# A change to a kernel

A Trainium2 kernel in raw Bass. Each change is traced through the code before it is run; then its result is given, and at the end why.

## The inputs

From the reference program:

~~~python
D_MODEL = 1024
BATCH = 1
SEQ = 512
DEPTH = 1
CHUNK = 64
MIX_WIDTH = D_MODEL
GM_WIDTH = MIX_WIDTH // 2
GM_BLOCK = 128
GM_GROUPS = 4
GM_CH = GM_WIDTH // GM_GROUPS
MLA_HEADS = 8
QK_NOPE = 64
QK_ROPE = 32
QK_DIM = QK_NOPE + QK_ROPE
V_DIM = 64
MLA_WIDTH = MLA_HEADS * V_DIM
Q_LORA = 384
KV_LORA = 256
ROPE_THETA = 10000.0
Q_BLOCK = 128
IN_COLS = 2 * GM_WIDTH + Q_LORA + KV_LORA + QK_ROPE
N_EXPERTS = 64
TOP_K = 8
N_GROUPS = 8
TOPK_GROUPS = 4
EXPERT_FF = 256
SHARED_FF = 256
ROUTED_SCALE = 2.5
EXPERT_BLOCK = 8
EPS = 1e-6
kernel_name = "hybrid_gmlp_mla_moe_adaln_trunk"
_drawn_inputs = setup_inputs
def setup_inputs(seed: int = 0) -> dict:
    key = jax.random.key(seed)
    ks = jax.random.split(key, 32)
    L, D = DEPTH, D_MODEL
    def nrm(k, shape, scale):
        return jax.random.normal(k, shape, dtype=jnp.float32) * scale
    def gain(k, shape):
        return 1.0 + 0.02 * jax.random.normal(k, shape, dtype=jnp.float32)
    offset = jax.random.randint(ks[2], (BATCH, 1), 0, 256, dtype=jnp.int32) * CHUNK
    positions = offset + jnp.arange(SEQ, dtype=jnp.int32)[None, :]
    return {
        "x": nrm(ks[0], (BATCH, SEQ, D), 1.0),
        "c": nrm(ks[1], (BATCH, D), 1.0),
        "positions": positions,
        "norm_mix_g": gain(ks[3], (L, D)),
        "norm_ffn_g": gain(ks[4], (L, D)),
        "w_ada": nrm(ks[5], (L, D, 6 * D), 0.5 * D ** -0.5),
        "b_ada": nrm(ks[6], (L, 6 * D), 0.02),
        "w_in": nrm(ks[7], (L, D, IN_COLS), D ** -0.5),
        "gm_ln_g": gain(ks[8], (L, GM_GROUPS, GM_CH)),
        "gm_ln_b": nrm(ks[9], (L, GM_GROUPS, GM_CH), 0.02),
        "gm_ws": nrm(ks[10], (L, GM_GROUPS, GM_BLOCK, GM_BLOCK), GM_BLOCK ** -0.5),
        "gm_bs": gain(ks[11], (L, GM_GROUPS, GM_BLOCK)),
        "q_a_g": gain(ks[12], (L, Q_LORA)),
        "w_q_up": nrm(ks[13], (L, Q_LORA, MLA_HEADS * QK_DIM), Q_LORA ** -0.5),
        "kv_a_g": gain(ks[14], (L, KV_LORA)),
        "w_kv_up": nrm(ks[15], (L, KV_LORA, MLA_HEADS * (QK_NOPE + V_DIM)), KV_LORA ** -0.5),
        "q_norm_g": gain(ks[16], (L, QK_DIM)),
        "k_norm_g": gain(ks[17], (L, QK_DIM)),
        "out_norm_g": gain(ks[18], (L, MIX_WIDTH)),
        "w_out": nrm(ks[19], (L, MIX_WIDTH, D), MIX_WIDTH ** -0.5),
        "w_router": nrm(ks[20], (L, D, N_EXPERTS), D ** -0.5),
        "router_bias": nrm(ks[21], (L, N_EXPERTS), 0.01),
        "w_exp_gate": nrm(ks[22], (L, N_EXPERTS, D, EXPERT_FF), D ** -0.5),
        "w_exp_up": nrm(ks[23], (L, N_EXPERTS, D, EXPERT_FF), D ** -0.5),
        "w_exp_down": nrm(ks[24], (L, N_EXPERTS, EXPERT_FF, D), EXPERT_FF ** -0.5),
        "w_sh_gate": nrm(ks[25], (L, D, SHARED_FF), D ** -0.5),
        "w_sh_up": nrm(ks[26], (L, D, SHARED_FF), D ** -0.5),
        "w_sh_down": nrm(ks[27], (L, SHARED_FF, D), SHARED_FF ** -0.5),
    }
def setup_inputs(seed=0):
    import zlib
    import numpy as np
    out = dict(_drawn_inputs(seed))
    spreads = {}
    factors = {'norm_mix_g': 4.232,
     'gm_ln_g': 27.906,
     'gm_ln_b': 32.392,
     'gm_bs': 23.117,
     'q_a_g': 8.0,
     'kv_a_g': 4.703,
     'q_norm_g': 5.923,
     'k_norm_g': 8.0,
     'out_norm_g': 3.948,
     'norm_ffn_g': 2.926}
    for name, (base, spread) in spreads.items():
        noise = np.random.default_rng([zlib.crc32(name.encode()), seed]).standard_normal(out[name].shape)
        drawn = base * np.exp(spread * noise) if base else spread * noise
        out[name] = __import__('jax').numpy.asarray(drawn.astype(out[name].dtype))
    for name, factor in factors.items():
        out[name] = (out[name] * factor).astype(out[name].dtype)
    return out
~~~

## The kernel

This version passes the check below. Parts that the changes do not touch are left out, as marked.

~~~python
from contextlib import ExitStack
import numpy as np
import concourse.bass as bass
from concourse import mybir
F32 = mybir.dt.float32
F32R = mybir.dt.float32r
I32 = mybir.dt.int32
ALU = mybir.AluOpType
ACT = mybir.ActivationFunctionType
AX = mybir.AxisListType
P = 128
KB = 1024
# ... lines 13 to 25 left out
def trunk_kernel(nc, a, out):
    S, D = a["x"].shape[1:]
    T = S // P
    C = D // P
    GW = a["gm_ln_g"].shape[1] * a["gm_ln_g"].shape[2]
    GG, GB = a["gm_ws"].shape[1:3]
    QL, KL = a["q_a_g"].shape[1], a["kv_a_g"].shape[1]
    QC, KC = QL // P, KL // P
    QD = a["q_norm_g"].shape[1]
    H = a["w_q_up"].shape[2] // QD
    KVD = a["w_kv_up"].shape[2] // H
# ... lines 37 to 39 left out
    RH = ROPE // 2
    IN = a["w_in"].shape[2]
    LAT = IN - 2 * GW
    NE, _, FF = a["w_exp_gate"].shape[1:]
    FC = FF // P
# ... lines 45 to 53 stand in the diff
    inv_freq = (1.0 / (np.float32(ROPE_THETA) ** (np.arange(0, ROPE, 2, dtype=np.float32) / np.float32(ROPE)))).astype(np.float32)
    h2_dram = nc.dram_tensor("h2_rows", [S, D + NE], F32).ap()
    out_rows = out.rearrange("b s d -> (b s) d")
    with ExitStack() as ctx:
# ... lines 58 to 60 left out
        def at(name, kb, shape, dt=F32):
            return nc.alloc_sbuf_tensor_at(name, shape, dt, offset=base + int(kb * KB))
        def sem(name):
            return ctx.enter_context(nc.semaphore(name))
# ... lines 65 to 80 stand in the diff
        w_q = at("w_q_sb", 126, [P, QC, H * QD])
        w_kv = at("w_kv_sb", 135, [P, KC, H * KVD])
        q = at("q_sb", 96, [P, T, H, QD])
        k = at("k_sb", 108, [P, T, H, QD])
# ... lines 85 to 111 left out
        gffn = at("gffn", 124, [P, D])
# ... lines 113 to 135 left out
        HC = C // 2
# ... lines 137 to 163 left out
        place = [186.0]
        def small(name, shape, dt=F32):
            t = at(name, place[0], shape, dt)
            place[0] += -(-int(np.prod(shape[1:])) // 8) / 32
            assert place[0] <= 207, name
            return t
        ident = small("ident", [P, P])
        ones = small("ones", [P, P])
# ... lines 172 to 175 left out
        part = small("part", [P, 1])
        backward = small("backward", [P, T])
        epsc = small("epsc", [P, 1])
# ... lines 179 to 186 stand in the diff
        latss = small("latss", [P, T, 2])
        qkss = small("qkss", [P, 2, T, H])
        oss = small("oss", [P, T, 2])
        xeT_high.append(at("xeT_high1", place[0], [P, C, P], F32R))
        xeT_low.append(at("xeT_low1", place[0] + 4, [P, C, P], F32R))
        ln_g = small("ln_g", [P, GW])
        ln_b = small("ln_b", [P, GW])
        ws_raw = small("ws_raw", [P, GG, GB])
        lsq = at("lsq", place[0], [P, QL])
        ws_low = small("ws_low", [P, GG, GB])
        bsT = small("bsT", [P, GG])
        qa_g = small("qa_g", [P, QC])
        kva_g = small("kva_g", [P, KC])
        qn_g = small("qn_g", [P, QD])
        kn_g = small("kn_g", [P, QD])
# ... lines 202 to 205 left out
        ang = small("ang", [P, T, RH])
        turns = small("turns", [P, T, RH])
        cos = small("cos", [P, T, RH])
        sin = small("sin", [P, T, RH])
# ... lines 210 to 212 left out
        slots = [small(f"slots{i}", [P, 2]) for i in range(4)]
        list_i = small("list_i", [P, 2 * MAXX], I32)
        list_f = small("list_f", [P, 2 * MAXX])
# ... lines 216 to 229 stand in the diff
            "up_mm", "up_ok", "sq_ok", "ssq_ok", "qstd_ok", "ang_ok", "trig_ok", "qk_ok", "qkT_tr", "qkT_ok"))
        (s_mm, nmax_ok, exp_ok, pT_tr, pT_ok, av_mm, o_ok, mix_v, oss_ok, ostd_ok, orstd_ok, mix_ok, mixT_tr, out_mm,
         x1_ok, ss2_ok, std2_ok, h2_ok, st_h2, h2T_tr, h2T_ok, rt_mm, sco_ok, selm_ok, pos_mm, lmat_ok, list_mm,
         list_ok) = (sem(n) for n in (
# ... lines 234 to 236 left out
        flip_set, key_ok, key_tr, found_ok, found_tr, foundT_ok, flip_mm, src_ok, wts_ok, st_w, w_ok = (sem(n) for n in (
            "flip_set", "key_ok", "key_tr", "found_ok", "found_tr", "foundT_ok", "flip_mm", "src_ok", "wts_ok", "st_w", "w_ok"))
        (sgu_mm, ssilu_ok, shw_ok, shT_tr, shT_ok, sd_mm, sh_ok) = (sem(n) for n in (
            "sgu_mm", "ssilu_ok", "shw_ok", "shT_tr", "shT_ok", "sd_mm", "sh_ok"))
        ld_gu = [[sem(f"ld_gu{half}_{i}") for i in range(2)] for half in range(2)]
        ld_d = [sem("ld_d0"), sem("ld_d1")]
        ld_xe = [sem(f"ld_xe{i}") for i in range(4)]
        gu_high_ok = [sem("gu_high0_ok"), sem("gu_high1_ok")]
        gu_low_ok = [sem("gu_low0_ok"), sem("gu_low1_ok")]
        (d_high_ok, d_low_ok, xe_high_ok, xe_low_ok, hwT_high_ok, hwT_low_ok, gu_mm0, st_y, bias_zero, wup_high_ok, wup_ok, latT_low_ok, wout_high_ok, wout_ok, mixT_high_ok, mixT_low_ok) = (sem(n) for n in (
            "d_high_ok", "d_low_ok", "xe_high_ok", "xe_low_ok", "hwT_high_ok", "hwT_low_ok", "gu_mm0", "st_y", "bias_zero", "wup_high_ok", "wup_ok", "latT_low_ok", "wout_high_ok", "wout_ok", "mixT_high_ok", "mixT_low_ok"))
        (oh_ok, idx_mm, idx_ok, xeT_tr, gu_mm, silu_ok, hw_ok, hwT_tr, d_mm,
         oute_ok, st_x, posx_ok) = (sem(n) for n in (
# ... lines 250 to 269 left out
        apart_sem = {"sp": sem("sp_apart"), "pool": sem("pool_apart")}
# ... lines 271 to 281 left out
        def extra_blocks(eng, step):
            eng.wait_ge(list_ok, 2)
            n = eng.value_load(nextra[0:1, 0:1], min_val=0, max_val=MAXX)
            with eng.If(n > 0):
                with eng.Fori(0, n) as i:
# ... lines 287 to 293 stand in the diff
        w_ada_v = a["w_ada"][0].rearrange("(p c) n -> p c n", c=C)
        def bcast(ap, n):
            return ap.rearrange("l n -> (l n)").unsqueeze(0).to_broadcast([P, n])
        lat_cuts = [(n0, min(n0 + BANK, LAT)) for n0 in range(0, LAT, BANK)]
# ... lines 298 to 303 left out
        ups = [(w_q_high[:], w_q_low[:], w_q[:])] + [(w_kv_high[c][:], w_kv_low[:, c], w_kv[:, c]) for c in range(KC)]
        block = ctx.enter_context(nc.Block())
        @block.sync
# ... lines 307 to 337 stand in the diff
            sp.wait_ge(proj_mm, U0 + T)
            sp.dma_start(w_out[:, 0:C // 2], w_out_v[:, 0:C // 2]).then_inc(ld_wout[0], 16)
            sp.dma_start(w_r[:], a["w_router"][0].rearrange("(p c) n -> p c n", c=C)).then_inc(ld["wr"], 16)
            sp.wait_ge(qk_ok, 2)
            sp.dma_start(gffn[:], bcast(a["norm_ffn_g"], D)).then_inc(ld["gffn"], 16)
            for t in range(T - 1):
                sp.wait_ge(h2_ok, t + 1)
                sp.dma_start(h2_dram[t * P:(t + 1) * P, 0:D], h2[:, t]).then_inc(st_h2, 16)
            sp.wait_ge(out_mm, 2 * T)
            for dst, name in ((ws_g, "w_sh_gate"), (ws_u, "w_sh_up")):
                sp.dma_start(dst[:], a[name][0].rearrange("(p c) n -> p c n", c=C)).then_inc(ld["wsh"], 16)
            sp.wait_ge(h2_ok, T)
            sp.dma_start(h2_dram[(T - 1) * P:T * P, 0:D], h2[:, T - 1]).then_inc(st_h2, 16)
            sp.dma_start(ws_d[:], a["w_sh_down"][0].rearrange("(p c) n -> p c n", c=FC)).then_inc(ld["wsd"], 16)
            def load_gate_up(e, i, half):
                for m, w in enumerate(("w_exp_gate", "w_exp_up")):
                    src = a[w][0, bass.ds(e, 1)].rearrange("o (p c) n -> p (o c) n", c=C)[:, half * HC:(half + 1) * HC, :]
                    sp.dma_start(w_gu[half][i][:, m], src).then_inc(ld_gu[half][i], 16)
            def load_down(e, i):
                src = a["w_exp_down"][0, bass.ds(e, 1)].rearrange("o (p c) n -> p (o c) n", c=FC)
                for j in range(FC):
                    sp.dma_start(w_d[i][:, j], src[:, j]).then_inc(ld_d[i], 16)
# ... lines 360 to 384 left out
        def _(pool):
            pool.memset(ones[:], 1.0).then_inc(consts, 1)
            pool.memset(epsc[:], EPS).then_inc(consts, 1)
            pool.wait_ge(consts, 2)
            pool.affine_select(out=ident[:], in_=ones[:], compare_op=ALU.is_equal, fill=0.0, base=0, pattern=[[-1, P]], channel_multiplier=1).then_inc(consts, 1)
            pool.iota(tok[:], pattern=[[P, T]], base=0, channel_multiplier=1, allow_small_or_imprecise_dtypes=True).then_inc(consts, 1)
            for i in range(RH):
                last = pool.memset(freq[:, i:i + 1], float(inv_freq[i]))
            last.then_inc(consts, 1)
            pool.affine_select(out=tri[:], in_=ones[:], compare_op=ALU.is_gt, fill=0.0, base=0, pattern=[[1, P]], channel_multiplier=-1).then_inc(consts, 1)
            pool.affine_select(out=gtri[:], in_=ones[:, 0:N_GROUPS ** 2].rearrange("p (a b) -> p a b", a=N_GROUPS), compare_op=ALU.is_gt, fill=0.0, base=0,
                               pattern=[[1, N_GROUPS], [-1, N_GROUPS]], channel_multiplier=0).then_inc(consts, 1)
# ... lines 397 to 411 stand in the diff
                if n % 2 == 0:
                    pool.wait_ge(ld_wout[i // 2], 16)
                if n == 2:
# ... lines 415 to 420 left out
            pool.affine_select(out=flip[:], in_=ones[:], compare_op=ALU.is_equal, fill=0.0, base=1 - P, pattern=[[1, P]], channel_multiplier=1).then_inc(flip_set, 1)
            pool.iota(eblk[:, 0], pattern=[[0, 3], [1, NE]], base=0, channel_multiplier=0, allow_small_or_imprecise_dtypes=True)
            pool.iota(eblk[:, 1], pattern=[[P, 3], [0, NE]], base=P, channel_multiplier=0, allow_small_or_imprecise_dtypes=True).then_inc(pool_step, 1)
# ... lines 424 to 429 left out
            def scatter(rows, i):
                apart(pool, "pool")
                pool.indirect_dma_start(out_rows, bass.IndirectOffsetOnAxis(ap=rows, axis=0), oute[i][:], None,
                                        bounds_check=last_row, oob_is_err=False, compute_op=ALU.add).then_inc(st_y, 16)
            pool.wait_ge(wts_ok, 1)
            pool.dma_start(h2_dram.rearrange("(t p) d -> p t d", p=P)[:, :, D:D + NE], wts[:]).then_inc(st_w, 16)
# ... lines 436 to 464 left out
        @block.tensor
        def _(pe):
            def three_passes(dst, xh, xl, wh, wl, start, stop):
# ... lines 468 to 531 stand in the diff
                ada_sum(ADA_FIRST + T + t)
            pe.wait_ge(latn_ok, 1)
            pe.wait_ge(proj_ok, V0 + T)
            for c in range(QC + KC):
                for t in range(T):
                    src = lat[:, t, c:QL:QC] if c < QC else lat[:, t, QL + c - QC:QL + KL:KC]
                    last = pe.transpose(bank[2 + c][:, t * P:(t + 1) * P], src, ident[:])
# ... lines 539 to 552 stand in the diff
                        last = three_passes(bank[i % 8][:, 0:n1 - n0], latT_high[:, c0 + c, tokens], latT_low[c0 + c][:, tokens], wh, wl, c == 0, c == cn - 1)
                    last.then_inc(up_mm, 1)
            pe.wait_ge(ld["wu"], 16)
# ... lines 556 to 568 left out
            pe.wait_ge(proj_ok, U0 + T)
            head_transposes(0, q)
            pe.wait_ge(v_ok, 1)
            for g in range(GG):
                pe.matmul(bank[(7, 0, 1, 6)[g]][:], ws_raw[:, g, :], v[:, :, g * P:(g + 1) * P], start=True, stop=True).then_inc(gate_mm, 1)
            head_transposes(1, k)
            pe.wait_ge(qkT_ok, 4 * T)
            pe.wait_ge(gate_ok, GG)
            def scores(i):
# ... lines 578 to 580 left out
                pe.matmul(bank[i % NSB][:, 0:(t + 1) * P], qT[0:QD, hd, t * P:(t + 1) * P], kT[0:QD, hd, 0:(t + 1) * P], start=True, stop=True).then_inc(s_mm, 1)
# ... lines 582 to 707 left out
            pe.wait_ge(ld["wsh"], 32)
# ... lines 709 to 723 left out
            pe.wait_ge(ld["wsd"], 16)
# ... lines 725 to 729 left out
            pe.transpose(bank[1][:, 0:P], found[:], ident[:]).then_inc(found_tr, 1)
# ... lines 731 to 745 left out
            pe.matmul(bank[6][:, 0:2 * MAXX], ones[0:MAXX, :], lmat[0:MAXX], start=True, stop=True).then_inc(list_mm, 1)
# ... lines 747 to 760 left out
                gate_up(0, n, n)
                hidden_T(0, n)
                down(n)
# ... lines 764 to 772 stand in the diff
                (ln_b[:], bcast(a["gm_ln_b"].rearrange("l g c -> l (g c)"), GW)),
                (bsT[:], a["gm_bs"].rearrange("l g t -> t (l g)")),
                (qa_g[:], a["q_a_g"].rearrange("l (p c) -> p (l c)", c=QC)),
                (kva_g[:], a["kv_a_g"].rearrange("l (p c) -> p (l c)", c=KC)),
                (qn_g[:], bcast(a["q_norm_g"], QD)),
                (kn_g[:], bcast(a["k_norm_g"], QD)),
                (on_g[:], a["out_norm_g"].rearrange("l (p c) -> p (l c)", c=C)),
                (rbias[:], bcast(a["router_bias"], NE)),
            ]
# ... lines 782 to 814 stand in the diff
            act.wait_ge(lrstd_ok, 1)
            for t in range(T):
                for s, (n0, n1) in enumerate(((0, QL), (QL, QL + KL))):
                    last = act.activation(lat[:, t, n0:n1], lat[:, t, n0:n1], ACT.Copy, scale=latss[:, t, s:s + 1])
            last.then_inc(latn_ok, 1)
            act.wait_ge(ld["wq"], 32)
            act.wait_ge(proj_mm, V0)
            for high, _, whole in ups:
                act.copy(high, whole).then_inc(wup_high_ok, 1)
            def gelu(dst, i, t):
                act.wait_ge(proj_mm, i + 1)
                act.activation(dst[:, t, :], bank[2 + i % 4][:, 0:GW], ACT.Gelu).then_inc(proj_ok, 1)
            for t in range(T):
                gelu(v, V0 + t, t)
                copy_mod(ADA_FIRST + T + t)
            for c in range(QC + KC):
                act.wait_ge(latT_tr, c + 1)
# ... lines 832 to 838 stand in the diff
            act.wait_ge(kpe_ok, T)
            HH = H // 2
            for t in range(T):
                for m in range(4):
                    i = 4 * t + m
                    act.wait_ge(up_mm, i + 1)
                    if m < 2:
                        act.copy(q[:, t, m * HH:(m + 1) * HH, :], bank[i % 8][:, 0:HH * QD].rearrange("p (h d) -> p h d", h=HH)).then_inc(up_ok, 1)
                    else:
                        src = bank[i % 8][:].rearrange("p (h d) -> p h d", h=HH)
                        act.copy(k[:, t, (m - 2) * HH:(m - 1) * HH, 0:NOPE], src[:, :, 0:NOPE])
                        act.copy(vv[:, t, (m - 2) * HH:(m - 1) * HH, :], src[:, :, NOPE:KVD]).then_inc(up_ok, 1)
                for s, z in enumerate((q, k)):
# ... lines 852 to 854 left out
                    act.activation(sq[:, s], z[:, t], ACT.Square).then_inc(sq_ok, 1)
            act.wait_ge(ssq_ok, 2 * T)
            act.activation(qkss[:], qkss[:], ACT.Sqrt, bias=epsc[:], scale=1.0 / QD).then_inc(qstd_ok, 1)
            act.wait_ge(g1_ok, 1)
            for t in range(T):
                gelu(u, U0 + t, t)
            for i in range(4 * T):
# ... lines 862 to 864 left out
                if s and r == 0:
                    act.wait_ge(gate_ok, GG)
                act.copy((qT, kT)[s][0:QD, half * 4:half * 4 + 4, t * P:(t + 1) * P], bank[2 + i % 4][0:QD, :].rearrange("p (h n) -> p h n", h=4)).then_inc(qkT_ok, 1)
            def exponential(i):
# ... lines 869 to 872 left out
                act.activation(prob[i % NPB][:, 0:(t + 1) * P], bank[i % NSB][:, 0:(t + 1) * P], ACT.Exp, bias=nmax[:, t, hd:hd + 1],
                               accum_out=den[:, t, hd:hd + 1]).then_inc(exp_ok, 1)
            def prob_copy(i):
# ... lines 876 to 879 left out
                act.copy(probT[i % NPB][:, 0:(t + 1) * P], bank[NSB + i % NTB][:, 0:(t + 1) * P]).then_inc(pT_ok, 1)
# ... lines 881 to 886 left out
            act.activation(oss[:], oss[:], ACT.Sqrt, bias=epsc[:], scale=1.0 / GW).then_inc(ostd_ok, 1)
# ... lines 888 to 891 left out
            for c in range(C):
                act.wait_ge(mixT_tr, c + 1)
                act.activation(mixT_high[:, c, :], bank[c % 6][:], ACT.Copy, scale=on_g[:, c:c + 1]).then_inc(mixT_high_ok, 1)
# ... lines 895 to 999 left out
        def _(dve):
            steps = [0]
            def link(ins):
# ... lines 1003 to 1010 stand in the diff
            link(dve.tensor_tensor(ang[:], posf[:].unsqueeze(2).to_broadcast([P, T, RH]), freq[:].unsqueeze(1).to_broadcast([P, T, RH]), ALU.mult))
            link(dve.tensor_scalar(turns[:], ang[:], float(1.0 / (2 * np.pi)), MAGIC, ALU.mult, ALU.add))
            link(dve.tensor_scalar(turns[:], turns[:], -MAGIC, None, ALU.add))
            for piece in TWO_PI:
                link(dve.scalar_tensor_tensor(ang[:], turns[:], -piece, ang[:], ALU.mult, ALU.add))
# ... lines 1016 to 1069 stand in the diff
            for c in range(QC + KC):
                dve.wait_ge(latT_ok, c + 1)
                gain = qa_g[:, c:c + 1] if c < QC else kva_g[:, c - QC:c - QC + 1]
                dve.scalar_tensor_tensor(latT_low[c][:], bank[2 + c][:], gain, latT_high[:, c, :].bitcast(F32), ALU.mult, ALU.subtract).then_inc(latT_low_ok, 1)
            for t in range(T):
                dve.wait_ge(proj_ok, V0 + t + 1)
# ... lines 1076 to 1083 left out
            dve.wait_ge(ld["small"], 16 * NSMALL)
# ... lines 1085 to 1090 left out
            dve.tensor_tensor(v[:], v[:], ln_b[:].unsqueeze(1).to_broadcast([P, T, GW]), ALU.add).then_inc(v_ok, 1)
            link(dve.tensor_scalar(qn_g[:], qn_g[:], scale, None, ALU.mult))
            for i in range(2 * T):
                t, s = divmod(i, 2)
                dve.wait_ge(sq_ok, i + 1)
                dve.tensor_reduce(qkss[:, s, t, :], sq[:, s], AX.X, ALU.add).then_inc(ssq_ok, 1)
            dve.wait_ge(qstd_ok, 1)
            link(dve.reciprocal(qkss[:], qkss[:]))
            dve.wait_ge(trig_ok, 2)
            dve.wait_ge(ssq_ok, 2 * T)
            for s, (z, gain) in enumerate(((q, qn_g), (k, kn_g))):
# ... lines 1102 to 1115 left out
                dve.tensor_tensor(z2, rt[2][:], rt[3][:], ALU.add).then_inc(qk_ok, 1)
                dve.wait_ge(qk_ok, s + 1)
            dve.wait_ge(proj_ok, U0 + T)
            for g in range(GG):
                dve.wait_ge(gate_mm, g + 1)
                dve.scalar_tensor_tensor(mixed[:, :, g * P:(g + 1) * P], bank[(7, 0, 1, 6)[g]][:].rearrange("p (t n) -> p t n", t=T), bsT[:, g:g + 1],
                                         u[:, :, g * P:(g + 1) * P], ALU.add, ALU.mult).then_inc(gate_ok, 1)
# ... lines 1123 to 1127 left out
            def outputs(t):
                dve.wait_ge(av_mm, (t + 1) * H)
                link(dve.reciprocal(den[:, t, :], den[:, t, :]))
                dve.tensor_tensor(mixed[:, t, GW:D].rearrange("p (h d) -> p h d", h=H), bank[6 + t % 2][:].rearrange("p (h d) -> p h d", h=H),
                                  den[:, t, :].unsqueeze(2).to_broadcast([P, H, VD]), ALU.mult).then_inc(o_ok, 1)
# ... lines 1133 to 1139 left out
            dve.wait_ge(gate_ok, GG)
# ... lines 1141 to 1146 left out
            dve.reciprocal(oss[:], oss[:]).then_inc(orstd_ok, 1)
            dve.wait_ge(orstd_ok, 1)
            for t in range(T):
                last = dve.tensor_scalar(mixed[:, t, 0:GW], mixed[:, t, 0:GW], oss[:, t, 0:1], None, ALU.mult)
            last.then_inc(mix_v, 1)
            for c in range(C):
# ... lines 1153 to 1159 stand in the diff
                for m in range(2):
                    i = 2 * t + m
                    cols = slice(m * BANK, (m + 1) * BANK)
                    dve.wait_ge(out_mm, i + 1)
                    dve.tensor_tensor(xtmp[:, cols], bank[i % 4][:], mod[:, GATE1, cols], ALU.mult).then_inc(x1_ok, 1)
                    dve.wait_ge(x1_ok, i + 1)
                    link(dve.tensor_tensor(x[:, t, cols], x[:, t, cols], xtmp[:, cols], ALU.add))
                dve.tensor_tensor_reduce(h2[:, t], x[:, t], x[:, t], 1.0, 0.0, ALU.mult, ALU.add, ss[:, t:t + 1]).then_inc(ss2_ok, 1)
            def norm2(t):
# ... lines 1169 to 1171 left out
                dve.tensor_tensor(h2[:, t], h2[:, t], mod[:, SH2], ALU.add).then_inc(h2_ok, 1)
# ... lines 1173 to 1205 left out
            dve.tensor_tensor(keys[:].rearrange("p s h e -> p h s e"), selm[:].rearrange("p (h s) e -> p h s e", h=2),
                              backward[:].rearrange("p (h s) -> p h s", h=2).unsqueeze(3).to_broadcast([P, 2, 2, NE]), ALU.mult).then_inc(key_ok, 1)
# ... lines 1208 to 1210 left out
            dve.scalar_tensor_tensor(wts[:], comb[:], ROUTED_SCALE, wsum[:].unsqueeze(2).to_broadcast([P, T, NE]), ALU.mult, ALU.mult).then_inc(wts_ok, 1)
# ... lines 1212 to 1271 left out
            for r in range(P // 8):
                best = found[:, 8 * r:8 * r + 8]
                now = bank[0][:, 0:2 * P] if r == 0 else left[:]
                ins = dve.max(best, now)
# ... lines 1276 to 1299 left out
            pos = bank[6][:, 0:T * NE].rearrange("p (t e) -> p t e", t=T)
# ... lines 1301 to 1378 left out
~~~

## The check

Each version is built for the chip and then run in the instruction-level simulator with its race detector on. The run must end, and the outputs must be finite and agree with the reference within bounds. A version can fail by a data race, a semaphore race, a deadlock, NaN or inf, wrong values, a read of memory that it has not written, or a refusal by the build. The simulator fills memory that was never written with NaN and refuses most reads of bytes that still belong to an earlier tile.

## Change 1, to the kernel above

~~~diff
--- before.py
+++ after.py
@@ -45,9 +45,8 @@
     EG = NE // N_GROUPS
     BANK = 512
     ADA = a["w_ada"].shape[2] // BANK
-    ADA_PE = (0, 2)
-    ADA_DVE = tuple(j for j in range(ADA) if j not in ADA_PE)
     ADA_FIRST = 4
+    HK = C // 2
     MAXX = 32
     NSMALL = 9
     scale = float(QD) ** -0.5
@@ -65,16 +64,17 @@
         bank = [ctx.enter_context(nc.psum_tensor(f"bank{i}", [P, BANK], F32)) for i in range(8)]
         x = at("x_sb", 0, [P, T, D])
         mod = at("mod_rows", 16, [P, 6, D])
-        SH1, G1, GATE1, SH2, G2, GATE2 = range(6)
+        GATE1, SH2, G2, GATE2 = 2, 3, 4, 5
         w_u = at("w_u_sb", 40, [P, C, GW])
         w_v = at("w_v_sb", 56, [P, C, GW])
         w_lat = at("w_lat_sb", 72, [P, C, LAT])
-        ada_w = [at(f"ada_w{i}", kb, [P, C, BANK]) for i, kb in enumerate((94, 110, 167, 40))]
+        ada_w = [at(f"ada_w{i}", kb, [P, C, BANK]) for i, kb in enumerate((94, 110, 40))]
         h = at("h_sb", 126, [P, T, D])
         hT = at("hT", 143, [P, C, S])
-        cbc = at("cbc", 159, [P, C, P])
-        gmix = at("gmix", 163, [P, D])
-        bias0 = [at(f"bias0_{i}", 163 + 2 * i, [P, BANK]) for i in range(2)]
+        first_w = [at(f"first_w{i}", kb, [P, HK, D]) for i, kb in enumerate((94, 110, 167, 40))]
+        acc_sh1 = at("acc_sh1", 159, [P, D])
+        acc_g1 = at("acc_g1", 28, [P, D])
+        bias0 = [at(f"bias0_{i}", kb, [P, BANK]) for i, kb in enumerate((163, 165, 16))]
         u = at("u_sb", 159, [P, T, GW])
         v = at("v_sb", 167, [P, T, GW])
         lat = at("lat_sb", 175, [P, T, LAT])
@@ -179,8 +179,7 @@
         freq = small("freq", [P, RH])
         cT = small("cT", [P, C])
         cact = small("cact", [P, C])
-        b_ada = small("b_ada_rows", [P, BANK])
-        acc = [small(f"ada_acc{i}", [P, BANK]) for i in range(2)]
+        acc = [small(f"ada_acc{i}", [P, BANK]) for i in range(3)]
         ss = small("ss", [P, T])
         lnst = small("lnst", [P, T * GG, 6])
         lnmv = small("lnmv", [P, T * GG, 2])
@@ -216,14 +215,18 @@
         nextra = small("nextra", [P, 1], I32)
         cnt = small("cnt", [P, NE])
         posx = small("posx", [P, T])
-        ld = {n: sem("ld_" + n) for n in ("x", "c", "bada", "pos", "gmix", "gffn", "small", "ws", "wlat", "wv", "wu", "wq", "wr", "wsh", "wsd")}
-        ld_ada = [sem(f"ld_ada{i}") for i in range(4)]
+        gmix_col = small("gmix_col", [P, C])
+        b_col = [small("b_sh1_col", [P, C]), small("b_g1_col", [P, C])]
+        sh1_col = small("sh1_col", [P, C])
+        g1_col = small("g1_col", [P, C])
+        ld = {n: sem("ld_" + n) for n in ("x", "c", "pos", "gmix", "gffn", "small", "ws", "wlat", "wv", "wu", "wq", "wr", "wsh", "wsd")}
+        ld_ada = [sem(f"ld_ada{i}") for i in range(3)]
+        ld_first = [ld_ada[0], ld_ada[1], sem("ld_first2"), ld_ada[2]]
         ld_wout = [sem("ld_wout0"), sem("ld_wout1")]
-        ld_bias = [sem("ld_bias0"), sem("ld_bias1")]
-        (consts, dve_step, pool_step, silu_c, cbc_ok, ada_pe, ada_dve, acc_ok, ada_mm, mod_ok, g1_ok,
-         g2_ok, ss_ok, std_ok, h_ok, hT_tr, hT_ok, wsT_tr, wsT_ok, proj_mm, proj_ok) = (sem(n) for n in (
-            "consts", "dve_step", "pool_step", "silu_c", "cbc_ok", "ada_pe", "ada_dve", "acc_ok", "ada_mm",
-            "mod_ok", "g1_ok", "g2_ok", "ss_ok", "std_ok", "h_ok", "hT_tr", "hT_ok", "wsT_tr", "wsT_ok", "proj_mm", "proj_ok"))
+        (consts, dve_step, pool_step, silu_c, rs_ok, col_ok, col_mm, ada_dve, acc_ok, ada_mm, mod_ok, g1_ok,
+         g2_ok, ss_ok, std_ok, h_ok, hT_tr, hT_raw, hT_ok, wsT_tr, wsT_ok, proj_mm, proj_ok) = (sem(n) for n in (
+            "consts", "dve_step", "pool_step", "silu_c", "rs_ok", "col_ok", "col_mm", "ada_dve", "acc_ok", "ada_mm",
+            "mod_ok", "g1_ok", "g2_ok", "ss_ok", "std_ok", "h_ok", "hT_tr", "hT_raw", "hT_ok", "wsT_tr", "wsT_ok", "proj_mm", "proj_ok"))
         (stats_ok, vstats_ok, vstd_ok, lstd_ok, lrstd_ok, latn_ok, latT_tr, latT_ok, v_ok, gate_mm, gate_ok, kpe_ok, up_mm, up_ok, sq_ok,
          ssq_ok, qstd_ok, ang_ok, trig_ok, qk_ok, qkT_tr, qkT_ok) = (sem(n) for n in (
             "stats_ok", "vstats_ok", "vstd_ok", "lstd_ok", "lrstd_ok", "latn_ok", "latT_tr", "latT_ok", "v_ok", "gate_mm", "gate_ok", "kpe_ok",
@@ -287,7 +290,8 @@
                     step(i)
             return n
         def ada_buffer(j):
-            return (j, 16) if j < ADA_FIRST else (j % 2, 16 * (j // 2))
+            n = j - ADA_FIRST
+            return n % 3, 32 * (n // 3 + 1) + (16, 16, 32)[n % 3]
         def shared_banks(t):
             return ((3, 2), (3, 2), (4, 5), (4, 5))[t]
         x_dram = a["x"].rearrange("b (t p) d -> p (b t) d", p=P)
@@ -307,31 +311,31 @@
         def _(sp):
             sp.dma_start(cT[:], a["c"].rearrange("b (p c) -> p (b c)", c=C)).then_inc(ld["c"], 16)
             w_in_v = a["w_in"][0].rearrange("(p c) n -> p c n", c=C)
-            for j in range(ADA):
+            for n in range(ADA_FIRST):
+                s, k0 = divmod(n, 2)
+                src = w_ada_v[:, k0 * HK:(k0 + 1) * HK, s * D:(s + 1) * D]
+                if n < ADA_FIRST - 1:
+                    sp.dma_start(first_w[n][:], src).then_inc(ld_first[n], 16)
+                else:
+                    for c in range(0, HK, 2):
+                        sp.dma_start(first_w[n][:, c:c + 2], src[:, c:c + 2]).then_inc(ld_first[n], 16)
+                if n == 0:
+                    sp.dma_start(x[:], x_dram).then_inc(ld["x"], 16)
+            sp.dma_start(w_lat[:], w_in_v[:, :, 2 * GW:]).then_inc(ld["wlat"], 16)
+            sp.wait_ge(bias_zero, 1)
+            for j in range(ADA_FIRST, ADA):
                 i, _ = ada_buffer(j)
-                if j >= ADA_FIRST:
-                    before = j - ADA_FIRST if j < ADA_FIRST + 2 else j - 2
-                    if before in ADA_PE:
-                        sp.wait_ge(ada_pe, ADA_PE.index(before) + 1)
-                    else:
-                        sp.wait_ge(ada_dve, ADA_DVE.index(before) + 1)
+                sp.wait_ge(ada_dve, (1, 2, 4)[i] if j < ADA_FIRST + 3 else j - 2)
                 sp.dma_start(ada_w[i][:], w_ada_v[:, :, j * BANK:(j + 1) * BANK]).then_inc(ld_ada[i], 16)
-                if j == 1:
-                    sp.dma_start(x[:], x_dram).then_inc(ld["x"], 16)
-                if j == ADA_FIRST - 1:
-                    sp.dma_start(w_lat[:], w_in_v[:, :, 2 * GW:]).then_inc(ld["wlat"], 16)
-                if j == ADA_FIRST + 1:
-                    sp.wait_ge(bias_zero, 1)
-                for b in {ADA_FIRST + 1: (ADA_FIRST, ADA_FIRST + 1)}.get(j, (j,) if j > ADA_FIRST + 1 else ()):
-                    sp.dma_start(bias0[b % 2][0:1, :], a["b_ada"][:, b * BANK:(b + 1) * BANK]).then_inc(ld_bias[b % 2], 16)
-                if j == ADA_FIRST + 1:
+                sp.dma_start(bias0[i][0:1, :], a["b_ada"][:, j * BANK:(j + 1) * BANK]).then_inc(ld_ada[i], 16)
+                if j == ADA_FIRST + 2:
                     sp.dma_start(w_v[:], w_in_v[:, :, GW:2 * GW]).then_inc(ld["wv"], 16)
-                    sp.wait_ge(ada_dve, 2)
-                    sp.dma_start(w_u[:], w_in_v[:, :, 0:GW]).then_inc(ld["wu"], 16)
                 if j == ADA_FIRST + 4:
                     sp.wait_ge(hT_tr, 2 * T)
                     sp.dma_start(w_q[:], a["w_q_up"][0].rearrange("(p c) n -> p c n", c=QC)).then_inc(ld["wq"], 16)
                     sp.dma_start(w_kv[:], a["w_kv_up"][0].rearrange("(p c) n -> p c n", c=KC)).then_inc(ld["wq"], 16)
+            sp.wait_ge(ada_dve, ADA)
+            sp.dma_start(w_u[:], w_in_v[:, :, 0:GW]).then_inc(ld["wu"], 16)
             w_out_v = a["w_out"][0].rearrange("(p c) n -> p c n", c=C)
             sp.wait_ge(up_mm, 4 * T)
             sp.dma_start(w_out[:, C // 2:C], w_out_v[:, C // 2:C]).then_inc(ld_wout[1], 16)
@@ -397,15 +401,15 @@
             pool.iota(iota[:], pattern=[[1, P]], base=0, channel_multiplier=0, allow_small_or_imprecise_dtypes=True).then_inc(consts, 1)
             pool.iota(backward[:], pattern=[[-P, T]], base=int(LAST), channel_multiplier=-1, allow_small_or_imprecise_dtypes=True).then_inc(consts, 1)
             pool.iota(part[:], pattern=[[0, 1]], base=0, channel_multiplier=1, allow_small_or_imprecise_dtypes=True).then_inc(consts, 1)
+            pool.memset(bias0[0][:], 0.0)
+            pool.memset(bias0[1][:], 0.0)
+            pool.memset(bias0[2][:], 0.0).then_inc(bias_zero, 1)
             pool.wait_ge(ld["ws"], 16)
             pool.affine_select(out=ws_low[:], in_=ws_raw[:], compare_op=ALU.is_ge, fill=0.0, base=0, pattern=[[0, GG], [-1, GB]], channel_multiplier=1).then_inc(consts, 1)
-            pool.wait_ge(g1_ok, 1)
-            pool.memset(bias0[0][:], 0.0)
-            pool.memset(bias0[1][:], 0.0).then_inc(bias_zero, 1)
             for t in range(T):
                 pool.wait_ge(proj_ok, (t + 1) * NL)
                 if t == 0:
-                    pool.wait_ge(ada_dve, len(ADA_DVE))
+                    pool.wait_ge(ada_dve, ADA)
                 pool.tensor_copy(k[:, t, :, NOPE:QD], lat[:, t, QL + KL:LAT].unsqueeze(1).to_broadcast([P, H, ROPE])).then_inc(kpe_ok, 1)
             pool.wait_ge(up_mm, 4 * T)
             for n, i in enumerate((2, 3, 0, 1)):
@@ -468,64 +472,55 @@
                 pe.matmul(dst, xh, wh, start=start, stop=False)
                 pe.matmul(dst, xh, wl, start=False, stop=False)
                 return pe.matmul(dst, xl, wh, start=False, stop=stop)
-            def bias_row(j):
-                pe.matmul(bank[j % 2][:], ident[0:ADA, j:j + 1].to_broadcast([ADA, P]), b_ada[0:ADA, :], start=False, stop=True).then_inc(ada_mm, 1)
-            pe.wait_ge(consts, 3)
-            pe.wait_ge(cbc_ok, 1)
-            pe.wait_ge(ld["bada"], 16)
+            def column_sums(s):
+                acc_s = (acc_sh1, acc_g1)[s]
+                pe.wait_ge(col_ok, s + 1)
+                for c in range(C):
+                    last = pe.matmul(bank[s][:, c:c + 1], acc_s[:, c::C], ones[:, 0:1], start=True, stop=True)
+                last.then_inc(col_mm, 1)
             def ada_sum(j):
-                n = ADA_DVE.index(j)
+                n = j - ADA_FIRST
                 pe.wait_ge(acc_ok, n + 1)
-                if j >= 2:
-                    pe.wait_ge(mod_ok, j - 1)
-                if j < ADA_FIRST:
-                    pe.matmul(bank[j % 2][:], ones[:], acc[n % 2][:], start=True, stop=False)
-                    bias_row(j)
-                else:
-                    pe.matmul(bank[j % 2][:], ones[:], acc[n % 2][:], start=True, stop=True).then_inc(ada_mm, 1)
-            for j in range(ADA_FIRST):
-                if j == 2:
-                    pe.wait_ge(consts, 11)
-                    for g in range(GG):
-                        last = pe.transpose(bank[2][:, g * GB:(g + 1) * GB], ws_low[:, g, :], ident[:])
-                    last.then_inc(wsT_tr, 1)
-                if j in ADA_DVE:
-                    ada_sum(j)
-                    continue
-                buf, loads = ada_buffer(j)
-                pe.wait_ge(ld_ada[buf], loads)
-                if j >= 2:
-                    pe.wait_ge(mod_ok, j - 1)
-                for c in range(C):
-                    last = pe.matmul(bank[j % 2][:], cbc[:, c, :], ada_w[buf][:, c, :], start=(c == 0), stop=False)
-                last.then_inc(ada_pe, 1)
-                bias_row(j)
+                if n >= 2:
+                    pe.wait_ge(mod_ok, n - 1)
+                pe.matmul(bank[j % 2][:], ones[:], acc[n % 3][:], start=True, stop=True).then_inc(ada_mm, 1)
             def h_transposes(t):
                 pe.wait_ge(h_ok, t + 1)
                 for half in range(2):
                     i = 2 * t + half
-                    if i >= 2:
-                        pe.wait_ge(hT_ok, i - 1)
+                    if i >= 4:
+                        pe.wait_ge(hT_raw, i - 3)
                     for c4 in range(4):
-                        last = pe.transpose(bank[6 + half][:, c4 * P:(c4 + 1) * P], h[:, t, half * 4 + c4::C], ident[:])
+                        last = pe.transpose(bank[4 + i % 4][:, c4 * P:(c4 + 1) * P], h[:, t, half * 4 + c4::C], ident[:])
                     last.then_inc(hT_tr, 1)
             def projection(i, t, w, n0, n1):
                 if i >= 4:
                     pe.wait_ge(proj_ok, i - 3)
                 for c in range(C):
+                    if i == 0:
+                        pe.wait_ge(hT_ok, c + 1)
                     last = pe.matmul(bank[2 + i % 4][:, 0:n1 - n0], hT[:, c, t * P:(t + 1) * P], w[:, c, n0:n1], start=(c == 0), stop=(c == C - 1))
                 last.then_inc(proj_mm, 1)
+            pe.wait_ge(consts, 3)
             h_transposes(0)
             h_transposes(1)
+            column_sums(0)
+            h_transposes(2)
+            h_transposes(3)
+            column_sums(1)
             pe.wait_ge(ld["wlat"], 16)
-            pe.wait_ge(wsT_ok, 1)
-            for t in range(T):
-                pe.wait_ge(hT_ok, 2 * t + 2)
+            pe.wait_ge(hT_raw, 2 * T)
+            for t in range(T):
                 for m, (n0, n1) in enumerate(lat_cuts):
                     projection(t * NL + m, t, w_lat, n0, n1)
-                if t + 2 < T:
-                    h_transposes(t + 2)
-                ada_sum(ADA_FIRST + t)
+                    if t and m == 0:
+                        ada_sum(ADA_FIRST + t - 1)
+                if t == 2:
+                    pe.wait_ge(consts, 11)
+                    for g in range(GG):
+                        last = pe.transpose(bank[6][:, g * GB:(g + 1) * GB], ws_low[:, g, :], ident[:])
+                    last.then_inc(wsT_tr, 1)
+            ada_sum(ADA_FIRST + T - 1)
             pe.wait_ge(ld["wv"], 16)
             for t in range(T):
                 projection(V0 + t, t, w_v, 0, GW)
@@ -539,14 +534,15 @@
                 last.then_inc(latT_tr, 1)
             pe.wait_ge(wup_ok, 1 + KC)
             pe.wait_ge(latT_low_ok, QC + KC)
-            pe.wait_ge(mod_ok, ADA)
-            HQ, HK = H // 2 * QD, H // 2 * KVD
+            pe.wait_ge(mod_ok, ADA - ADA_FIRST)
+            pe.wait_ge(wsT_ok, 1)
+            HQ, HV = H // 2 * QD, H // 2 * KVD
             for t in range(T):
                 for m in range(4):
                     i = 4 * t + m
                     if i >= 8:
                         pe.wait_ge(up_ok, i - 7)
-                    c0, cn, n0, n1 = (0, QC, m * HQ, (m + 1) * HQ) if m < 2 else (QC, KC, (m - 2) * HK, (m - 1) * HK)
+                    c0, cn, n0, n1 = (0, QC, m * HQ, (m + 1) * HQ) if m < 2 else (QC, KC, (m - 2) * HV, (m - 1) * HV)
                     tokens = slice(t * P, (t + 1) * P)
                     for c in range(cn):
                         wh, wl = (w_q_high[:, c, n0:n1], w_q_low[:, c, n0:n1]) if m < 2 else (w_kv_high[c][:, n0:n1], w_kv_low[:, c, n0:n1])
@@ -764,9 +760,40 @@
             extra_blocks(pe, extra)
         @block.scalar
         def _(act):
-            act.dma_start(b_ada[0:ADA, :], a["b_ada"].rearrange("l (j n) -> (l j) n", n=BANK)).then_inc(ld["bada"], 16)
             act.dma_start(posi[:], a["positions"].rearrange("b (t p) -> p (b t)", p=P), allow_slow_non_contiguous=True).then_inc(ld["pos"], 16)
-            act.dma_start(gmix[:], bcast(a["norm_mix_g"], D)).then_inc(ld["gmix"], 16)
+            act.dma_start(gmix_col[:], a["norm_mix_g"].rearrange("l (p c) -> p (l c)", c=C)).then_inc(ld["gmix"], 16)
+            for s in range(2):
+                act.dma_start(b_col[s][:], a["b_ada"][:, s * D:(s + 1) * D].rearrange("l (p c) -> p (l c)", c=C)).then_inc(ld["gmix"], 16)
+            act.wait_ge(ld["c"], 16)
+            act.activation(cact[:], cT[:], ACT.Silu).then_inc(silu_c, 1)
+            def copy_mod(j):
+                act.wait_ge(ada_mm, j - ADA_FIRST + 1)
+                act.copy(mod[:, j // 2, j % 2 * BANK:(j % 2 + 1) * BANK], bank[j % 2][:]).then_inc(mod_ok, 1)
+            act.wait_ge(ld["x"], 16)
+            for t in range(T):
+                last = act.activation(h[:, t], x[:, t], ACT.Square, accum_out=ss[:, t:t + 1])
+            last.then_inc(ss_ok, 1)
+            act.wait_ge(ss_ok, 1)
+            act.wait_ge(consts, 2)
+            act.activation(ss[:], ss[:], ACT.Sqrt, bias=epsc[:], scale=1.0 / D).then_inc(std_ok, 1)
+            act.wait_ge(rs_ok, 1)
+            def normed(t):
+                act.activation(h[:, t], x[:, t], ACT.Copy, scale=ss[:, t:t + 1]).then_inc(h_ok, 1)
+            def hT_copy(t):
+                for half in range(2):
+                    act.wait_ge(hT_tr, 2 * t + half + 1)
+                    act.copy(hT[:, half * 4:half * 4 + 4, t * P:(t + 1) * P], bank[4 + (2 * t + half) % 4][:].rearrange("p (c n) -> p c n", c=4)).then_inc(hT_raw, 1)
+            normed(0)
+            normed(1)
+            normed(2)
+            hT_copy(0)
+            normed(3)
+            hT_copy(1)
+            hT_copy(2)
+            hT_copy(3)
+            act.wait_ge(ang_ok, 1)
+            act.activation(sin[:], ang[:], ACT.Sin).then_inc(trig_ok, 1)
+            act.activation(cos[:], turns[:], ACT.Sin).then_inc(trig_ok, 1)
             act.dma_start(ws_raw[:], a["gm_ws"].rearrange("l g t s -> t (l g) s")).then_inc(ld["ws"], 16)
             smalls = [
                 (ln_g[:], bcast(a["gm_ln_g"].rearrange("l g c -> l (g c)"), GW)),
@@ -782,33 +809,14 @@
             assert len(smalls) == NSMALL
             for dst, src in smalls:
                 act.dma_start(dst, src, allow_slow_non_contiguous=True).then_inc(ld["small"], 16)
-            act.wait_ge(ld["c"], 16)
-            act.activation(cact[:], cT[:], ACT.Silu).then_inc(silu_c, 1)
-            act.wait_ge(ang_ok, 1)
-            act.activation(sin[:], ang[:], ACT.Sin).then_inc(trig_ok, 1)
-            act.activation(cos[:], turns[:], ACT.Sin).then_inc(trig_ok, 1)
-            def copy_mod(j):
-                act.wait_ge(ada_mm, j + 1)
-                act.copy(mod[:, j // 2, j % 2 * BANK:(j % 2 + 1) * BANK], bank[j % 2][:]).then_inc(mod_ok, 1)
-            act.wait_ge(ss_ok, 1)
-            act.wait_ge(consts, 2)
-            act.activation(ss[:], ss[:], ACT.Sqrt, bias=epsc[:], scale=1.0 / D).then_inc(std_ok, 1)
-            for j in range(ADA_FIRST):
-                copy_mod(j)
-            def hT_copy(t):
-                for half in range(2):
-                    act.wait_ge(hT_tr, 2 * t + half + 1)
-                    act.copy(hT[:, half * 4:half * 4 + 4, t * P:(t + 1) * P], bank[6 + half][:].rearrange("p (c n) -> p c n", c=4)).then_inc(hT_ok, 1)
-            hT_copy(0)
-            hT_copy(1)
             for t in range(T):
                 for m, (n0, n1) in enumerate(lat_cuts):
                     i = t * NL + m
                     act.wait_ge(proj_mm, i + 1)
                     act.copy(lat[:, t, n0:n1], bank[2 + i % 4][:, 0:n1 - n0]).then_inc(proj_ok, 1)
-                if t + 2 < T:
-                    hT_copy(t + 2)
-                copy_mod(ADA_FIRST + t)
+                    if t and m == 0:
+                        copy_mod(ADA_FIRST + t - 1)
+            copy_mod(ADA_FIRST + T - 1)
             act.wait_ge(stats_ok, 1)
             act.activation(latss[:, :, 0], latss[:, :, 0], ACT.Sqrt, bias=epsc[:], scale=1.0 / QL).then_inc(lstd_ok, 1)
             act.activation(latss[:, :, 1], latss[:, :, 1], ACT.Sqrt, bias=epsc[:], scale=1.0 / KL).then_inc(lstd_ok, 1)
@@ -832,7 +840,7 @@
                 gain = qa_g[:, c:c + 1] if c < QC else kva_g[:, c - QC:c - QC + 1]
                 if c == 0:
                     act.wait_ge(ld["small"], 16 * NSMALL)
-                    act.wait_ge(ada_dve, len(ADA_DVE))
+                    act.wait_ge(ada_dve, ADA)
                 act.activation(latT_high[:, c, :], bank[2 + c][:], ACT.Copy, scale=gain).then_inc(latT_ok, 1)
             act.wait_ge(vstats_ok, 1)
             act.activation(lnmv[:, :, 1], lnmv[:, :, 1], ACT.Sqrt, bias=epsc[:]).then_inc(vstd_ok, 1)
@@ -1003,8 +1011,27 @@
                 steps[0] += 1
                 ins.then_inc(dve_step, 1)
                 dve.wait_ge(dve_step, steps[0])
+            def first_block(n):
+                s, k0 = divmod(n, 2)
+                acc_s, w = (acc_sh1, acc_g1)[s], first_w[n]
+                for c in range(HK):
+                    kc = k0 * HK + c
+                    if n < ADA_FIRST - 1 and c == 0:
+                        dve.wait_ge(ld_first[n], 16)
+                    elif n == ADA_FIRST - 1 and c % 2 == 0:
+                        dve.wait_ge(ld_first[n], 8 * c + 16)
+                    if kc == 0:
+                        ins = dve.tensor_scalar(acc_s[:], w[:, c, :], cact[:, kc:kc + 1], None, ALU.mult)
+                    else:
+                        ins = dve.scalar_tensor_tensor(acc_s[:], w[:, c, :], cact[:, kc:kc + 1], acc_s[:], ALU.mult, ALU.add)
+                    if kc < C - 1:
+                        link(ins)
+                if k0:
+                    ins.then_inc(col_ok, 1)
+                    dve.wait_ge(col_ok, s + 1)
+                dve.engine_nop().then_inc(ada_dve, 1)
             dve.wait_ge(silu_c, 1)
-            dve.tensor_copy(cbc[:], cact[:].unsqueeze(2).to_broadcast([P, C, P])).then_inc(cbc_ok, 1)
+            first_block(0)
             dve.wait_ge(ld["pos"], 16)
             dve.wait_ge(consts, 5)
             link(dve.tensor_copy(posf[:], posi[:]))
@@ -1016,54 +1043,54 @@
             link(dve.tensor_scalar(ang[:], ang[:], PI_BELOW, -PI_BELOW, ALU.min, ALU.max))
             link(dve.scalar_tensor_tensor(turns[:], ang[:], -1.0, ang[:], ALU.mult, ALU.max))
             dve.tensor_scalar(turns[:], turns[:], -1.0, float(np.pi / 2), ALU.mult, ALU.add).then_inc(ang_ok, 1)
+            dve.wait_ge(std_ok, 1)
+            dve.reciprocal(ss[:], ss[:]).then_inc(rs_ok, 1)
+            for n in range(1, ADA_FIRST):
+                first_block(n)
+            dve.wait_ge(ld["gmix"], 48)
+            dve.wait_ge(col_mm, 1)
+            dve.tensor_tensor(sh1_col[:], bank[0][:, 0:C], b_col[0][:], ALU.add)
+            dve.wait_ge(col_mm, 2)
+            link(dve.tensor_tensor(g1_col[:], bank[1][:, 0:C], b_col[1][:], ALU.add))
+            dve.scalar_tensor_tensor(g1_col[:], g1_col[:], 1.0, gmix_col[:], ALU.add, ALU.mult).then_inc(g1_ok, 1)
+            dve.wait_ge(g1_ok, 1)
+            dve.wait_ge(hT_raw, 2 * T)
+            for c in range(C):
+                dve.tensor_scalar(hT[:, c, :], hT[:, c, :], g1_col[:, c:c + 1], sh1_col[:, c:c + 1], ALU.mult, ALU.add).then_inc(hT_ok, 1)
             def ada_block(j):
-                n = ADA_DVE.index(j)
+                n = j - ADA_FIRST
                 buf, loads = ada_buffer(j)
                 dve.wait_ge(ld_ada[buf], loads)
-                if n >= 2:
-                    dve.wait_ge(ada_mm, ADA_DVE[n - 2] + 1)
+                if n >= 3:
+                    dve.wait_ge(ada_mm, n - 2)
                 w = ada_w[buf]
-                if j < ADA_FIRST:
-                    link(dve.tensor_scalar(acc[n % 2][:], w[:, 0, :], cact[:, 0:1], None, ALU.mult))
-                else:
-                    dve.wait_ge(ld_bias[j % 2], 16 * ((j - ADA_FIRST) // 2 + 1))
-                    link(dve.scalar_tensor_tensor(acc[n % 2][:], w[:, 0, :], cact[:, 0:1], bias0[j % 2][:], ALU.mult, ALU.add))
+                link(dve.scalar_tensor_tensor(acc[n % 3][:], w[:, 0, :], cact[:, 0:1], bias0[buf][:], ALU.mult, ALU.add))
                 for c in range(1, C):
-                    ins = dve.scalar_tensor_tensor(acc[n % 2][:], w[:, c, :], cact[:, c:c + 1], acc[n % 2][:], ALU.mult, ALU.add)
+                    ins = dve.scalar_tensor_tensor(acc[n % 3][:], w[:, c, :], cact[:, c:c + 1], acc[n % 3][:], ALU.mult, ALU.add)
                     if c < C - 1:
                         link(ins)
                 ins.then_inc(acc_ok, 1)
                 dve.wait_ge(acc_ok, n + 1)
                 dve.engine_nop().then_inc(ada_dve, 1)
-            ada_block(1)
-            dve.wait_ge(ld["x"], 16)
-            for t in range(T):
-                last = dve.tensor_tensor_reduce(h[:, t], x[:, t], x[:, t], 1.0, 0.0, ALU.mult, ALU.add, ss[:, t:t + 1])
-            last.then_inc(ss_ok, 1)
-            dve.wait_ge(std_ok, 1)
-            link(dve.reciprocal(ss[:], ss[:]))
-            dve.wait_ge(wsT_tr, 1)
-            dve.tensor_copy(ws_raw[:], bank[2][:].rearrange("p (g n) -> p g n", g=GG)).then_inc(wsT_ok, 1)
-            ada_block(3)
-            dve.wait_ge(mod_ok, ADA_FIRST)
-            dve.wait_ge(ld["gmix"], 16)
-            dve.scalar_tensor_tensor(mod[:, G1], mod[:, G1], 1.0, gmix[:], ALU.add, ALU.mult).then_inc(g1_ok, 1)
-            dve.wait_ge(g1_ok, 1)
-            for t in range(T):
-                link(dve.scalar_tensor_tensor(h[:, t], x[:, t], ss[:, t:t + 1], mod[:, G1], ALU.mult, ALU.mult))
-                dve.tensor_tensor(h[:, t], h[:, t], mod[:, SH1], ALU.add).then_inc(h_ok, 1)
-            for t in range(T):
-                ada_block(ADA_FIRST + t)
+            def lat_sums(t):
                 dve.wait_ge(proj_ok, NL * (t + 1))
                 link(dve.tensor_tensor_reduce(lsq[:, 0:QL], lat[:, t, 0:QL], lat[:, t, 0:QL], 1.0, 0.0, ALU.mult, ALU.add, latss[:, t, 0:1]))
                 last = dve.tensor_tensor_reduce(lsq[:, 0:KL], lat[:, t, QL:QL + KL], lat[:, t, QL:QL + KL], 1.0, 0.0, ALU.mult, ALU.add, latss[:, t, 1:2])
                 if t < T - 1:
                     link(last)
-            last.then_inc(stats_ok, 1)
+                else:
+                    last.then_inc(stats_ok, 1)
+            ada_block(ADA_FIRST)
+            for t in range(T):
+                ada_block(ADA_FIRST + 1 + t)
+                lat_sums(t)
+                if t == 2:
+                    dve.wait_ge(wsT_tr, 1)
+                    dve.tensor_copy(ws_raw[:], bank[6][:].rearrange("p (g n) -> p g n", g=GG)).then_inc(wsT_ok, 1)
             dve.wait_ge(lstd_ok, 2)
             dve.reciprocal(latss[:], latss[:]).then_inc(lrstd_ok, 1)
-            for t in range(T):
-                ada_block(ADA_FIRST + T + t)
+            for j in range(ADA_FIRST + T + 1, ADA):
+                ada_block(j)
             for i, (high, low, whole) in enumerate(ups):
                 dve.wait_ge(wup_high_ok, i + 1)
                 dve.tensor_tensor(low, whole, high.bitcast(F32), ALU.subtract).then_inc(wup_ok, 1)
@@ -1153,7 +1180,7 @@
                 dve.wait_ge(mixT_high_ok, c + 1)
                 dve.scalar_tensor_tensor(mixT_low[:, c, :], bank[c % 6][:], on_g[:, c:c + 1], mixT_high[:, c, :].bitcast(F32), ALU.mult, ALU.subtract).then_inc(mixT_low_ok, 1)
             dve.wait_ge(ld["gffn"], 16)
-            dve.wait_ge(mod_ok, ADA)
+            dve.wait_ge(mod_ok, ADA - ADA_FIRST)
             dve.scalar_tensor_tensor(mod[:, G2], mod[:, G2], 1.0, gffn[:], ALU.add, ALU.mult).then_inc(g2_ok, 1)
             dve.wait_ge(g2_ok, 1)
             def residual(t):
~~~

### Trace

1. Hunks in diff order.
 - Constants: ADA_PE and ADA_DVE go, and HK = 4 arrives.
 - SBUF: `ada_w` has three buffers (94, 110, 40). `first_w` has four (94, 110, 167, 40). `acc_sh1` is at 159, `acc_g1` at 28, and `bias0` at 163, 165 and 16. `cbc` and `gmix` go.
 - Smalls: `b_ada` goes, `acc` grows to three, and five [P, C] columns are added.
 - Semaphores: `ld_first`, `rs_ok`, `col_ok`, `col_mm` and `hT_raw` are new. `ld_bias`, `ada_pe` and `cbc_ok` go.
 - `ada_buffer`: new counts.
 - SP: first weights in four DMAs (the last split in two), bias on `ld_ada`, `w_u` last.
 - Pool: bias memsets move early.
 - PE: `column_sums`, h transposes over banks 4 to 7, and the ws transposes move into the lat loop on bank 6.
 - PE up-projections: HK there becomes HV, and a `wsT_ok` wait is added.
 - ACT: squares, `normed` and `hT_copy` come first. The ws and small DMAs come after the Sin calls.
 - DVE: `first_block`, in-place modulation of hT, `lat_sums`, and the ws copy after t == 2.
 - Residual: the `mod_ok` total becomes ADA - ADA_FIRST.

2. New buffers. `first_w` is 4*1024*4 = 16 KiB each: 94-110, 110-126, 167-183, 40-56. `w_lat` is 8*672*4 = 21 KiB at 72-93, so it is clear. Does lat (175-185.5) overwrite `first_w[2]`? lat is written after `proj_mm`, which follows `hT_ok`, which follows every `first_block` on DVE. This closes. `v` at 167 is later still.

3. `acc_g1` at 28-32 is mod row 3 (SH2). The first copy there is j = 6, after `ada_mm` reaches 3. That matmul follows `column_sums(1)` in PE order, and the Trainium skill (tensor engine page) has matmuls completing in program order. `bias0[2]` at 16-18 is mod row 0, and `copy_mod` now starts at row 2. `acc_sh1`, `bias0[0]` and `bias0[1]` lie under u. u is written after the U0 projections, whose weights load only after `sp.wait_ge(ada_dve, ADA)`. All closed.

4. Load counts. Buffer 0 has 16 from first_w, then 32 per trip, so its first wait is 32+16 = 48. Buffer 2 has 32 first and waits for 64. Buffer reuse: j = 4, 5, 6 wait for `ada_dve` 1, 2, 4, which are first_blocks 0, 1 and 3. j = 7 waits for 5, the nop after ada_block(4). At j = 15 the wait is 13, after ada_block(12), the last user of buffer 2. Bias bytes are covered by the same waits, and rows 1 to 127 are zeroed before `bias_zero`.

5. `first_w[3]` arrives as two DMAs on one semaphore: `.then_inc(ld_first[n], 16)` for c = 0 and c = 2. DVE waits `8 * c + 16`, that is 16 and then 32. Can the wait for 16 be met while the first piece is still landing? SP issues both with no wait between them. By the Trainium skill's DMA page, two DMAs in flight on one semaphore can fill each other's count. This is a real chip hazard. Whether the detector orders two DMAs of one queue is not settled by the printed lines. It stays open as a possible semaphore race.

6. Modulation. `acc_s[:, c::C]` gives 128 columns, and the matmul with a ones column puts feature p*8+c at partition p, column c. `b_col`, `gmix_col` and hT's `half * 4 + c4::C` use the same p*C+c layout. hT*g1 + sh1 matches the old formula. The eight single-column matmuls complete their groups separately, so start=True in the shared bank loses no partial sum. DVE reads banks 0 and 1 after `col_mm`. `ada_sum(4)` rewrites bank 0 only after `acc_ok`, which is later on DVE.

7. h and hT. The square outputs in h are overwritten by `normed` on ACT after `rs_ok`, which follows `ss_ok` and `std_ok`. The PE transpose i = 4 reuses bank 4 after `hT_raw` 1, and i = 7 reuses bank 7 after 4. DVE modifies hT after `hT_raw` 8. Projection 0 waits for `hT_ok` 1 to 8. Projections use banks 2 to 5 only after `hT_raw` 8. Closed.

8. Deadlock check on the lat loop. At t = 1, `ada_sum(4)` needs acc_ok 1, and ada_block(4) needs only its load. At t = 3, ada_sum(6) needs `mod_ok` 1, and ACT supplies it through copy_mod(4) after projection 2. DVE's ada_block(7) has n = 3 and waits `ada_mm` 1, given at t = 1. The wait for `wsT_tr` comes after lat_sums(2) and PE reaches it after t = 2; the ws DMA waits on nothing that needs it. No cycle.

9. The ws path, moved late. PE reads ws_low at t == 2:
 `last = pe.transpose(bank[6][:, g * GB:(g + 1) * GB], ws_low[:, g, :], ident[:])`
 Where is ws_low? The small area reads `lsq = at("lsq", place[0], [P, QL])`, then `ws_low = small("ws_low", [P, GG, GB])`. `at` does not advance `place`, so both start at the same byte. lsq covers 384*4 = 1536 bytes per partition, and ws_low covers 2048. The first three groups of ws_low lie under lsq.

10. Was it ordered before? The old DVE waited `wsT_tr` and copied the transposes out before any `tensor_tensor_reduce(lsq...)`. That wait moved to after lat_sums(2). Now lat_sums(0) waits only `dve.wait_ge(proj_ok, NL * (t + 1))`, which is 2, then writes `lsq[:, 0:QL]`. lat_sums(1) waits for 4 and lat_sums(2) for 6. All three come before `dve.wait_ge(wsT_tr, 1)`.

11. Does another chain put the ws_low accesses before lsq? Pool writes ws_low after `ld["ws"]` and signals `consts`. The only PE wait for that count, `pe.wait_ge(consts, 11)`, stands after the t = 2 projections. The proj_ok 2 and 4 that release lat_sums(0) and (1) come from projections 0 to 3, issued before it. DVE's own printed `consts` wait is 5. Pool's write and DVE's first lsq write are therefore unordered. On the other side, lat_sums(2) is released by proj_ok 6, which ACT raises from projections 4 and 5. The transposes follow those projections on PE with no link to DVE's reduction. PE's read and DVE's write of the same bytes are unordered too. Even if timing is lucky for one pair, lat_sums(0) after Pool's write would leave squares in ws_low. The race needs no special schedule.

12. Remaining places. bank 6 is last read as h data before `hT_raw` 8, the DVE copy precedes `wsT_ok`, and PE waits `wsT_ok` before bank 6 is reused for up projections. The transpose of c = 4 into bank 6 comes after `latn_ok`, which follows stats_ok on DVE after the ws copy. ws_raw is written after Pool has read it, through consts 11 and wsT_tr. Small growth is 160 bytes; the total cannot be formed.

13. Weighing. The alias of lsq and ws_low gives conflicting accesses on three engines with no ordering, and is certain on every schedule. The shared semaphore of step 5 is met earlier but depends on how DMA completion is treated. Wrong gate weights would follow the alias, but the race detector should speak first. The forecast is a data race on the bytes of ws_low.

Verdict before the run: it fails with a data race (chance of passing: 4 in 100).

### Result

The version failed with a semaphore race.

~~~text
SemaphoreRace: DVE (I-4228) waits for semaphore $116 ld_ada2 >= 16, which can be met by SP (I-243) (incremented it to 16) and also by SP (I-244) (incremented it to 32): on hardware the wait may pass after either.
~~~

## Trying a fix

Step 5 found it: I-243 and I-244 are the two pieces of `first_w[3]`; DVE's wait for 16 on `ld_ada2` cannot tell them apart. Each piece needs its own semaphore, so `ada_buffer` counts 16. The `lsq`/`ws_low` overlap of steps 9 to 11 is mended too.

~~~diff
--- before.py
+++ after.py
@@ -222,5 +222,5 @@
         ld = {n: sem("ld_" + n) for n in ("x", "c", "pos", "gmix", "gffn", "small", "ws", "wlat", "wv", "wu", "wq", "wr", "wsh", "wsd")}
         ld_ada = [sem(f"ld_ada{i}") for i in range(3)]
-        ld_first = [ld_ada[0], ld_ada[1], sem("ld_first2"), ld_ada[2]]
+        ld_first = [ld_ada[0], ld_ada[1], sem("ld_first2"), ld_ada[2], sem("ld_first4")]
         ld_wout = [sem("ld_wout0"), sem("ld_wout1")]
         (consts, dve_step, pool_step, silu_c, rs_ok, col_ok, col_mm, ada_dve, acc_ok, ada_mm, mod_ok, g1_ok,
@@ -292,5 +292,5 @@
         def ada_buffer(j):
             n = j - ADA_FIRST
-            return n % 3, 32 * (n // 3 + 1) + (16, 16, 32)[n % 3]
+            return n % 3, 32 * (n // 3 + 1) + 16
         def shared_banks(t):
             return ((3, 2), (3, 2), (4, 5), (4, 5))[t]
@@ -319,5 +319,5 @@
                 else:
                     for c in range(0, HK, 2):
-                        sp.dma_start(first_w[n][:, c:c + 2], src[:, c:c + 2]).then_inc(ld_first[n], 16)
+                        sp.dma_start(first_w[n][:, c:c + 2], src[:, c:c + 2]).then_inc(ld_first[n + c // 2], 16)
                 if n == 0:
                     sp.dma_start(x[:], x_dram).then_inc(ld["x"], 16)
@@ -1020,5 +1020,5 @@
                         dve.wait_ge(ld_first[n], 16)
                     elif n == ADA_FIRST - 1 and c % 2 == 0:
-                        dve.wait_ge(ld_first[n], 8 * c + 16)
+                        dve.wait_ge(ld_first[n + c // 2], 16)
                     if kc == 0:
                         ins = dve.tensor_scalar(acc_s[:], w[:, c, :], cact[:, kc:kc + 1], None, ALU.mult)
@@ -1084,8 +1084,11 @@
             for t in range(T):
                 ada_block(ADA_FIRST + 1 + t)
-                lat_sums(t)
                 if t == 2:
                     dve.wait_ge(wsT_tr, 1)
                     dve.tensor_copy(ws_raw[:], bank[6][:].rearrange("p (g n) -> p g n", g=GG)).then_inc(wsT_ok, 1)
+                    lat_sums(0)
+                    lat_sums(1)
+                if t >= 2:
+                    lat_sums(t)
             dve.wait_ge(lstd_ok, 2)
             dve.reciprocal(latss[:], latss[:]).then_inc(lrstd_ok, 1)
~~~

Each piece now has one increment behind its wait for 16, and buffer 2 next waits for 48: its first piece, weights and bias. One semaphore more is as many as before the change. Every `lsq` write follows `wsT_tr`, hence Pool's write and PE's read of `ws_low`. PE and ACT reach the transposes without `lat_sums`, so no cycle appears. A fault in left-out lines or a further hidden race remains the main risk. Chance of passing: 80 in 100.

The patched version passed the check.

The pass confirms that a semaphore for each piece ends the ambiguous wait; the patched version was not run on a chip. It cures the fault and keeps the split load. "Each piece needs its own semaphore" goes too far: one wait for 32 before both pieces would also do, at the cost of the early start. On DVE, `lat_sums(0)`, `lat_sums(1)` and `lat_sums(2)` now come after the ws copy. No run tested that hunk alone; its need rests on reading the code.

## Why change 1 failed

By the rule for a wait for at least a count, an uncounted increment is safe if it is ordered after the wait or after the increments counted; the second piece's is ordered after neither. Before the change each `ada_w` load was one DMA, waited for in full. The Trainium skill's DMA page gives the chip's side: DVE could multiply `w[:, 0, :]` or `w[:, 1, :]` before those bytes land (not run).

The trace in hindsight. Step 5 reached the real cause, with the right counts, and then left it open: "Whether the detector orders two DMAs of one queue is not settled by the printed lines." Nothing is ordered across DMA engines, and a DMA's packets may be spread over several, so the second piece's increments are not ordered after the first's. That was enough to decide against the wait for 16.

Step 13 then ranked the `lsq` alias first, although it conceded that step 5 is met earlier: `first_block(3)` precedes every `lat_sums` on DVE.

The alias of steps 9 to 11 is in the code, since `at` does not advance `place`, and the moved `wsT_tr` wait left it unordered. The patched version keeps the shared bytes and puts the printed `lsq` writes behind `wsT_tr` again. No run shows the alias reported. Step 13's "Wrong gate weights would follow the alias" is too strong: the missing order is there on every schedule, but whether the values go wrong depends on timing.

Step 4 checks a load that does not exist: `ADA` is 6 * 1024 / 512 = 12, so j ends at 11, where the wait is 9, after ada_block(8), the last user of buffer 1. Its conclusion on buffer reuse still stands.

To carry over. When a load is split into several DMAs on one semaphore with a wait for each piece, check whether each later piece's increment is ordered after the wait or after the increments that the wait counts. If it is ordered after neither, the wait is ambiguous, and the check can stop there before a data race that the program meets later.
